# A change to a kernel

A Trainium2 kernel in Tile. Each change is traced through the code before it is run; then its result is given, and at the end why.

## The inputs

From the reference program:

~~~python
D_MODEL = 2048
BATCH = 1
SEQ = 512
DEPTH = 2
PLE_DIM = 256
FOX_HEADS = 16
FOX_HEAD_DIM = 64
FOX_W = FOX_HEADS * FOX_HEAD_DIM
Q_BLOCK = 128
RWKV_HEADS = 16
RWKV_HEAD_SIZE = 64
RWKV_W = RWKV_HEADS * RWKV_HEAD_SIZE
RWKV_DECAY_LORA = 64
RWKV_ICLR_LORA = 64
RWKV_SHIFT_COLS = 3 * RWKV_W + RWKV_DECAY_LORA + RWKV_ICLR_LORA
AB_COLS = 4 * FOX_W + FOX_HEADS + RWKV_SHIFT_COLS + RWKV_W
AB_OUT = FOX_W + RWKV_W
GMLP_W = D_MODEL
GMLP_GROUPS = 16
GMLP_GROUP_CH = GMLP_W // GMLP_GROUPS
GMLP_CHUNK = 128
C_COLS = 3 * GMLP_W
N_AB_LAYERS = (DEPTH + 1) // 2
N_C_LAYERS = DEPTH // 2
RMS_EPS = 1e-6
LN_EPS = 1e-5
RWKV_GN_EPS = 64e-5
kernel_name = 'hybrid_fox_rwkv7_gmlp_sandwich_ple'
_drawn_inputs = setup_inputs
def setup_inputs(seed: int = 0) -> dict:
    key = jax.random.key(seed)
    ks = iter(jax.random.split(key, 40))
    nrm = lambda shape, scale: scale * jax.random.normal(next(ks), shape, jnp.float32)
    uni = lambda shape, lo, hi: jax.random.uniform(next(ks), shape, jnp.float32, lo, hi)
    E, C = N_AB_LAYERS, N_C_LAYERS
    return {
        'x': nrm((BATCH, SEQ, D_MODEL), 1.0),
        'p': nrm((DEPTH, BATCH, SEQ, PLE_DIM), 1.0),
        'norm_pre': 1.0 + nrm((DEPTH, D_MODEL), 0.02),
        'norm_post': 1.0 + nrm((DEPTH, D_MODEL), 0.02),
        'ab_w_in': nrm((E, D_MODEL, AB_COLS), D_MODEL ** -0.5),
        'fox_f_bias': uni((E, FOX_HEADS), 1.0, 5.0),
        'rwkv_mu': uni((E, RWKV_SHIFT_COLS), 0.0, 1.0),
        'rwkv_w0': uni((E, RWKV_W), -6.0, 1.0),
        'rwkv_w2': nrm((E, RWKV_DECAY_LORA, RWKV_W), 0.1),
        'rwkv_a0': nrm((E, RWKV_W), 0.1),
        'rwkv_a2': nrm((E, RWKV_ICLR_LORA, RWKV_W), 0.1),
        'rwkv_k_k': 0.85 + nrm((E, RWKV_W), 0.05),
        'rwkv_k_a': 1.0 + nrm((E, RWKV_W), 0.05),
        'rwkv_r_k': nrm((E, RWKV_HEADS, RWKV_HEAD_SIZE), 0.1),
        'rwkv_ln_g': 1.0 + nrm((E, RWKV_W), 0.02),
        'rwkv_ln_b': nrm((E, RWKV_W), 0.02),
        'ab_w_out': nrm((E, AB_OUT, D_MODEL), AB_OUT ** -0.5),
        'c_w_in': nrm((C, D_MODEL, C_COLS), D_MODEL ** -0.5),
        'c_ln_g': 1.0 + nrm((C, GMLP_W), 0.02),
        'c_ln_b': nrm((C, GMLP_W), 0.02),
        'c_w_s': nrm((C, GMLP_GROUPS, GMLP_CHUNK, GMLP_CHUNK), GMLP_CHUNK ** -0.5),
        'c_b_s': 1.0 + nrm((C, GMLP_GROUPS, GMLP_CHUNK), 0.01),
        'c_w_out': nrm((C, GMLP_W, D_MODEL), GMLP_W ** -0.5),
        'ple_w_proj': nrm((DEPTH, PLE_DIM, D_MODEL), PLE_DIM ** -0.5),
        'ple_w_gate': nrm((DEPTH, D_MODEL, D_MODEL), D_MODEL ** -0.5),
    }
def setup_inputs(seed=0):
    import zlib
    import numpy as np
    out = dict(_drawn_inputs(seed))
    spreads = {}
    factors = {'norm_post': 3.005,
     'rwkv_ln_g': 3.903,
     'rwkv_ln_b': 3.858,
     'c_ln_g': 8.0,
     'c_ln_b': 8.0,
     'c_b_s': 8.0}
    for name, (base, spread) in spreads.items():
        noise = np.random.default_rng([zlib.crc32(name.encode()), seed]).standard_normal(out[name].shape)
        drawn = base * np.exp(spread * noise) if base else spread * noise
        out[name] = __import__('jax').numpy.asarray(drawn.astype(out[name].dtype))
    for name, factor in factors.items():
        out[name] = (out[name] * factor).astype(out[name].dtype)
    return out
~~~

## The kernel

This version passes the check below. Parts that the changes do not touch are left out, as marked.

~~~python
# ... lines 1 to 5 stand in the diff
from concourse.masks import make_identity
F32 = mybir.dt.float32
F32R = mybir.dt.float32r
AF = mybir.ActivationFunctionType
ALU = mybir.AluOpType
AX = mybir.AxisListType
PSUM = bass.MemoryType.PSUM
P = 128
T = 512
D = 2048
KT = D // P
HP = 100000
GC = 4
# ... lines 19 to 23 left out
LNSET = "natural_log_exp_and_others"
C_Q, C_K, C_V, C_FA, C_GA = 0, 1024, 2048, 3072, 3088
C_R, C_RK, C_RV, C_LO, C_GB = 4112, 5136, 6160, 7184, 7312
C_GATES = [C_GA + n * P for n in range(8)] + [C_GB + n * P for n in range(8)]
AHEAD = C_GATES[:2:-1] + [C_V + n * P for n in range(8)]
# ... lines 29 to 31 left out
even = lambda n, first, last: [WIN * (first + (last - first) * k / (n - 1)) for k in range(n)]
# ... lines 33 to 35 left out
PREP = even(11, 1.3, 1.78)
PREP1 = even(11, 0.0, 0.24)
OPS = even(4, 1.83, 1.97), even(4, 0.06, 0.28)
OPS1 = even(4, 0.27, 0.38), even(4, 0.42, 0.56)
HEAD = even(2, 0.03, 0.18), even(2, 0.4, 0.6)
HEAD1 = even(2, 0.41, 0.48), even(2, 0.6, 0.7)
TOKENS = [1.03 * WIN], [0.02 * WIN]
WARM = 12
BLOCKS = [slice(n, n + 32) for n in range(0, P, 32)]
# ... lines 45 to 51 stand in the diff
}
def f(ap):
    return ap.bitcast(F32)
class Net:
    def __init__(self, tc, ins, out):
        self.tc = tc
        self.nc = tc.nc
        self.i = ins
# ... lines 60 to 62 left out
    def nm(self, s):
        self.n += 1
        return f"{s}_{self.n}"
    def t(self, pool, shape, tag, dt=F32, bufs=None):
        if bufs is None:
            bufs = BUFS.get(tag)
        if bufs is None:
            return pool.tile(shape, dt, tag=tag, name=self.nm(tag))
        return pool.tile(shape, dt, tag=tag, name=self.nm(tag), bufs=bufs)
# ... lines 72 to 74 left out
    def constants(self, cp, sp):
        nc, i = self.nc, self.i
        self.ident = self.t(cp, [P, P], "ident")
        make_identity(nc, self.ident)
        self.ones = self.t(cp, [P, P], "ones")
        nc.vector.memset(self.ones, 1.0)
        self.epsc = self.t(cp, [P, 4], "epsc")
        for j, v in enumerate((RMS_EPS, LN_EPS, GN_EPS, 1.0)):
            nc.vector.memset(self.epsc[:, j : j + 1], v)
        self.cols = {}
    def columns(self, n, cp, sp, ps, tag):
# ... lines 86 to 102 left out
        pt = self.t(ps, [P, 512], tag)
        nc.tensor.transpose(pt[:, :rows], st[:rows, :], self.ident[:rows, :rows])
        ct = self.t(cp, [P, rows], f"col{rows}")
        nc.vector.tensor_copy(ct, pt[:, :rows])
        o = 0
        for name, r in grp:
            self.cols[name] = ct[:, o : o + r]
            o += r
    def stream(self, wap, c0, n, kts, gen):
        nc = self.nc
        per = 512 // n if n >= P else 4
        rawk = min(2 * per, len(kts))
        for r0 in range(0, len(kts), rawk):
            raw = self.t(self.wraw, [P, 1024], "raw")
            rv = raw[:, : rawk * n].rearrange("p (k c) -> p k c", c=n)
            k0 = kts[r0]
            nc.sync.dma_start(
                rv, wap[k0 * P : (k0 + rawk) * P, c0 : c0 + n].rearrange("(k p) c -> p k c", p=P)
            )
            for s in range(0, rawk, per):
                m = min(per, rawk - s)
# ... lines 124 to 139 stand in the diff
            self.beat()
        return acc
    def weave(self, side):
        for _, step in self.side:
            step()
        self.side, self.beats = list(side), 0
    def beat(self):
        self.beats += 1
        while self.side and self.side[0][0] <= self.beats:
            self.side.pop(0)[1]()
    def led(self, gen, nk, pre):
        for k in range(nk):
            if pre is not None:
                pre(k)
            yield next(gen)
    def dense_tm(self, wap, c0, n, xhi, xlo, ps, tag="mm", pre=None):
        nc = self.nc
        nk = KT if pre is not None else len(xhi)
        accs = [self.t(ps, [P, T], tag) for _ in range(4)]
        for k, hi, lo in self.led(self.stream(wap, c0, n, list(range(nk)), None), nk, pre):
            for m in range(4):
                xh = xhi[k][:, m * P : (m + 1) * P]
                xl = xlo[k][:, m * P : (m + 1) * P]
                nc.tensor.matmul(accs[m][:, :n], xh, hi, start=(k == 0), stop=False)
                nc.tensor.matmul(accs[m][:, :n], xh, lo, start=False, stop=False)
                nc.tensor.matmul(accs[m][:, :n], xl, hi, start=False, stop=(k == nk - 1))
        return accs
    def split(self, src, scale, hi, lo):
        nc = self.nc
        nc.scalar.activation(hi, src, AF.Copy, scale=scale)
        return nc.vector.scalar_tensor_tensor(lo, src, scale, f(hi), ALU.mult, ALU.subtract)
# ... lines 171 to 183 left out
        for pp in BLOCKS:
# ... lines 185 to 205 left out
        same = self.same = {}
# ... lines 207 to 221 left out
        nc, same = self.nc, self.same
# ... lines 223 to 229 left out
        hi = self.t(pool, [P, T], tag + "h", F32R)
        lo = self.t(pool, [P, T], tag + "l", F32R)
# ... lines 232 to 236 left out
        acc = self.t(ps, [P, T], "pp")
        for j, part in enumerate(parts):
            nc.tensor.matmul(acc, mat, part, start=(j == 0), stop=(j == 1))
        return acc
    def lora_w(self, pr, wp):
        nc = self.nc
        for q, name in enumerate(("rwkv_w2", "rwkv_a2")):
            src = self.t(wp, [P, P], f"w2a2{q}")
# ... lines 245 to 251 left out
        acc = self.t(ps, [P, T], "pp")
# ... lines 253 to 255 left out
    def ln_exp(self, x, src, pre, post, after=None):
# ... lines 257 to 270 left out
        nc.scalar.activation(out, acc, AF.Copy, scale=om)
# ... lines 272 to 274 left out
    def rwkv_prep(self, pr, st, wp, ps):
# ... lines 276 to 282 left out
        nc.scalar.activation(sg, pz, AF.Sigmoid, bias=col("rwkv_w0"))
# ... lines 284 to 286 left out
        last = nc.scalar.activation(a, pa, AF.Sigmoid, bias=col("rwkv_a0"))
# ... lines 288 to 329 left out
    def rwkv_ops(self, st, h, wp):
# ... lines 331 to 337 left out
        for q in range(2):
            pp = slice(q * 64, q * 64 + 64)
# ... lines 340 to 351 left out
    def rwkv_head(self, st, h, wp, ps):
# ... lines 353 to 358 left out
        AT, A32, off, flip = (x[:, h * GC : h * GC + GC] for x in st["hd"])
# ... lines 360 to 366 left out
        for n, pp in enumerate(BLOCKS):
# ... lines 368 to 402 left out
        for a, src in enumerate((slice(0, 64), slice(64, 128))):
# ... lines 404 to 409 left out
    def rwkv_inverse(self, st, wp, ps):
# ... lines 411 to 414 left out
        diag = [(pp, pp) for pp in BLOCKS]
# ... lines 416 to 450 left out
        for pp in BLOCKS:
# ... lines 452 to 496 left out
    def rwkv_fin(self, pr, st, wp, ps):
# ... lines 498 to 509 left out
        rs = self.t(wp, [P, T], "gn")
        self.ln_exp(rs, pv, dict(bias=self.epsc[:, 2:3]), -0.5)
# ... lines 512 to 520 left out
        nc.gpsimd.tensor_tensor(Yt, Yt, bv, ALU.add)
        nc.sync.dma_start(self.yd[pr], Yt)
        yield
    def rwkv_all(self, dense, first, wp, ps):
        nc, tc = self.nc, self.tc
        sts = {}
        def start(pr):
# ... lines 528 to 531 left out
            for c0, m, dst in ((C_RK, 8, st["k"]), (C_R, 0, st["r"]), (C_RV, 16, st["v"])):
                acc = first.pop(0) if first else dense(c0 + pr * P)
                with tc.high_priority(HP):
                    self.shifted(acc, m + pr, dst, wp)
        def ahead():
            c0 = AHEAD[len(self.ahead)]
            acc = dense(c0)
            y = self.t(self.wsp, [P, T], "wlo")
            nc.scalar.copy(y, acc)
            self.ahead[c0] = self.gd[len(self.ahead)]
            nc.sync.dma_start(self.ahead[c0], y)
        prep = lambda pr: self.rwkv_prep(pr, sts[pr], wp, ps)
        ops = lambda pr, h: self.rwkv_ops(sts[pr], h, wp)
        head = lambda pr, h: self.rwkv_head(sts[pr], h, wp, ps)
        tokens = lambda pr, h: self.rwkv_tokens(sts[pr], h, wp, ps)
        inverse = lambda pr: self.rwkv_inverse(sts[pr], wp, ps)
        chain = lambda pr, h: self.rwkv_chain(sts[pr], h, wp, ps)
        fin = lambda pr: self.rwkv_fin(pr, sts[pr], wp, ps)
# ... lines 550 to 556 stand in the diff
            lead.append((at, lambda gen=gen: [0 for _ in gen]))
        self.weave(lead)
        start(1)
        for _ in range(EARLY[0]):
            ahead()
        todo = []
        def put(pr, n, step):
            todo.append((1 + 2 * WIN * pr + n, step))
        def run(pr, make, *args_places):
            *args, places = args_places
            gen = []
            def step():
                if not gen:
                    gen.append(make(*args))
                next(gen[0], None)
            for n in places:
                put(pr, n, step)
            put(pr, places[-1], lambda: [0 for _ in gen[0]])
# ... lines 575 to 579 left out
        for pr in range(8):
# ... lines 581 to 584 left out
            if pr > 0:
                run(pr, fin, pr - 1, FIN)
            if pr < 7:
                if pr == 0:
                    run(pr, prep, 1, PREP1)
                    run(pr, ops, 1, 0, OPS1[0])
                run(pr, ops, pr + 1, 1, OPS[1] if pr else OPS1[1])
                for h in range(NG):
                    run(pr, head, pr + 1, h, (HEAD if pr else HEAD1)[h])
                run(pr, inverse, pr + 1, STAGE)
                run(pr, tokens, pr + 1, 0, TOKENS[0])
            if pr < 6:
                run(pr, prep, pr + 2, PREP)
                run(pr, ops, pr + 2, 0, OPS[0])
        self.weave(sorted(todo, key=lambda x: x[0]))
        for pr, n in enumerate(BESIDE):
            if pr < 6:
# ... lines 602 to 612 stand in the diff
        raw = self.t(self.wraw, [P, 1024], "raw")[:, : KT * H].rearrange("p (k c) -> p k c", c=H)
        nc.sync.dma_start(raw, W[:, C_FA : C_FA + H].rearrange("(k p) c -> p k c", p=P))
        parts = []
        for k in (slice(0, KT // 2), slice(KT // 2, KT)):
            both = self.t(self.wsp, [P, 512], "whi", F32R)[:, : KT // 2 * 3 * H]
            v = both.rearrange("p (k a c) -> p k a c", a=3, c=H)
            with self.tc.high_priority(self.wpri):
                for j in range(2):
                    nc.scalar.copy(v[:, :, j], raw[:, k])
                nc.vector.tensor_tensor(v[:, :, 2], raw[:, k], f(v[:, :, 0]), ALU.subtract)
            parts += [both[:, j * 3 * H : (j + 1) * 3 * H] for j in range(KT // 2)]
        acc = self.t(ps, [P, T], "mm")
        for k in range(KT):
            nc.tensor.matmul(acc[0 : 3 * H], parts[k], xhi[k], start=(k == 0), stop=(k == KT - 1))
            if k < KT - 1:
                nc.tensor.matmul(acc[0:H], parts[k][:, 0:H], xlo[k], start=False, stop=False)
            if k == KT - 2:
                nc.tensor.matmul(acc[0:H], parts[k + 1][:, 0:H], xlo[k + 1], start=False, stop=False)
        fb = self.t(cp, [H, 1], "fb")
        nc.sync.dma_start(fb, i["fox_f_bias"].rearrange("a h -> h a"))
        z = self.t(wp, [P, T], "s")[0:H]
        nc.vector.tensor_copy(z, acc[0:H])
        nc.vector.tensor_tensor(z, z, acc[2 * H : 3 * H], ALU.add)
        e = self.t(wp, [P, T], "bt")[0:H]
        nc.scalar.activation(e, z, AF.Abs, bias=fb)
        nc.scalar.activation(e, e, AF.Exp, scale=-1.0)
        nc.scalar.activation(e, e, AF.Ln, bias=self.epsc[0:H, 3:4])
        nc.vector.tensor_scalar(z, z, fb, 0.0, ALU.add, ALU.min)
        nc.vector.tensor_tensor(z, z, e, ALU.subtract)
        one = self.t(wp, [P, T], "vt2")[0:H]
# ... lines 643 to 659 stand in the diff
        for q, own in enumerate(halves):
            nc.scalar.copy(Q[q][own], acc[own])
            nc.vector.tensor_tensor(Q[q][halves[1 - q]], acc[own], f(Q[q][own]), ALU.subtract)
        acc = ak()
        for q, own in enumerate(halves):
            for pp in halves:
                nc.scalar.copy(KH[q][pp], acc[own])
            for pp in halves:
                nc.vector.tensor_tensor(KL[q][pp], acc[own], f(KH[q][own]), ALU.subtract)
        vT = self.t(wp, [P, T], "vT")
        if cols[2] in self.ahead:
            nc.sync.dma_start(vT, self.ahead[cols[2]])
        else:
            nc.scalar.copy(vT, av())
        def tokens():
            pv = self.t(ps, [P, 4, P], self.tm())
            for m in range(4):
                nc.tensor.transpose(pv[:, m, :], vT[:, m * P : (m + 1) * P], self.ident)
            for q in range(2):
                v4 = V[q].rearrange("p (m t) -> p m t", t=P)
                src = pv[:, :, q * 64 : q * 64 + 64]
                nc.scalar.copy(v4[:, :, 0:64], src)
                nc.vector.tensor_tensor(v4[:, :, 64:128], src, f(v4[:, :, 0:64]), ALU.subtract)
        return (Q, KH, KL, V), tokens
    def fox_pair(self, pr, ld, y, scale, wp, ps):
        ld, tokens = ld
        GAP, FS, FT, FV, FW = (n * scale for n in FOX)
        side = [(FW, tokens)]
        for q, head in enumerate(zip(*ld)):
            st = {}
            for b in range(4):
                n = 4 * q + b
                side.append((GAP * n + FS, lambda st=st, b=b, q=q, head=head: self.fox_scores(2 * pr + q, b, st, head, wp, ps)))
                side.append((GAP * n + FT, lambda st=st, b=b: self.fox_probs(b, st, wp, ps)))
            side.append((GAP * n + FV, lambda st=st, q=q, head=head: self.fox_values(q, st, head, y, ps)))
        return sorted(side, key=lambda x: x[0])
    def fox_scores(self, h, b, st, head, wp, ps):
        nc = self.nc
        Q, KH, KL, _ = head
# ... lines 699 to 702 left out
        W = (b + 1) * P
# ... lines 704 to 724 left out
    def fox_probs(self, b, st, wp, ps):
        nc = self.nc
        s, W = st["s", b], (b + 1) * P
        pt = self.t(ps, [P, T], self.tm())
# ... lines 729 to 731 left out
        hi, lo = (x[:, 0 : b + 1, b, :] for x in st["PT"])
# ... lines 733 to 747 left out
    def row_rstd(self, acc, dst, after):
        n = acc.shape[0]
        self.ln_exp(dst, acc, dict(bias=self.epsc[0:n, 0:1], scale=1.0 / D), -0.5, after)
    def ple_x(self, layer, dp, ps):
# ... lines 752 to 755 left out
        for j in range(2):
            pt = self.t(ps, [P, T], "mm")
            for m in range(4):
                nc.tensor.transpose(pt[:, m * P : (m + 1) * P], pt_in[:, m, j * P : (j + 1) * P], self.ident)
            hi = self.t(dp, [P, T], f"phi{j}", F32R)
            lo = self.t(dp, [P, T], f"plo{j}", F32R)
            nc.scalar.copy(hi, pt)
            nc.vector.tensor_tensor(lo, pt, f(hi), ALU.subtract)
            his.append(hi)
            los.append(lo)
        return his, los
    def slot(self, kind, n, dt=F32R):
        pool = self.xp if kind == "xl" else self.ya
        return self.t(pool, [P, T], f"{kind}{n}", dt)
# ... lines 770 to 773 left out
    def x_pair(self, n):
        return self.xh(n), self.slot("xl", n)
    def finish(self, src, hi, lo):
        nc = self.nc
        nc.scalar.copy(hi, src)
        nc.vector.tensor_tensor(lo, src, f(hi), ALU.subtract)
    def gated(self, n, t, wp, tag, place):
        g = self.t(wp, [P, T], tag)
        self.nc.vector.tensor_tensor(g, self.y[n], t, ALU.mult)
# ... lines 783 to 795 stand in the diff
                    nc.tensor.matmul(accs[j], hi[:, js], xhi[k], start=(k == 0), stop=False)
                    nc.tensor.matmul(accs[j], hi[:, js], xlo[k], start=False, stop=False)
                    nc.tensor.matmul(accs[j], lo[:, js], xhi[k], start=False, stop=(k == nk - 1))
# ... lines 799 to 810 stand in the diff
            early(n)
        next(filler)
        with tc.high_priority(HP):
            pt = self.t(ps, [P, T], "mm")
            nc.tensor.matmul(pt, self.ones, accq, start=True, stop=True)
            self.row_rstd(pt, self.rstdB, last)
# ... lines 817 to 824 stand in the diff
            out[0].append(hi)
            out[1].append(lo)
        return update
    def run(self):
        tc = self.tc
        with ExitStack() as ctx:
            pool = lambda name, bufs: ctx.enter_context(tc.tile_pool(name=name, bufs=bufs))
# ... lines 832 to 838 stand in the diff
            self.fd = self.t(dp, [16, T], "fd")
# ... lines 840 to 846 stand in the diff
    def rest(self, cp):
        nc, tc, i = self.nc, self.tc, self.i
        npre, npost = self.cols["norm_pre"], self.cols["norm_post"]
        with ExitStack() as ctx:
# ... lines 851 to 863 stand in the diff
                    for n, acc in self.dense_all(i["ple_w_proj"][0], 0, self.pops, ps, 4):
                        pj.append(self.slot("yh", n, F32))
                        nc.scalar.copy(pj[n], acc)
                        if n == 3:
# ... lines 868 to 874 stand in the diff
                sg = self.t(wp, [P, T], "sg")
                after = nc.scalar.activation(sg, acc, AF.Sigmoid)
                nc.vector.tensor_tensor(sg, sg, pj[n], ALU.mult)
                nc.vector.tensor_tensor(h[n], h[n], sg, ALU.add)
                accq = self.add_sq(accq, h[n], n, wp)
                hi, lo = self.slot("yh", n), self.slot("yl", n)
                self.split(h[n], npre[:, 16 + n : 17 + n], hi, lo)
                cops[0].append(hi)
                cops[1].append(lo)
            yops = self.layer_c(cp, cops, accq, after, wp, ps)
            with ExitStack() as c2:
                pp = c2.enter_context(tc.tile_pool(name="pp1", bufs=1))
                pj, ops = [], ([], [])
                def early(n):
                    if n == 8:
                        self.pops = self.ple_x(1, pp, ps)
                def filler():
                    phi, plo = self.pops
                    for g in range(4):
                        accs = self.dense_tm(i["ple_w_proj"][1], g * T, T, phi, plo, ps)
                        for m in range(4):
                            pj.append(self.slot("yh", g * 4 + m, F32))
                            nc.scalar.copy(pj[-1], accs[m])
                        if g == 0:
                            yield
                update = self.post_norm(
                    i["c_w_out"][0], npost[:, 16:32], yops, "yl", h, ops,
                    wp, ps, early, filler(),
                )
                res = [None] * KT
                def tokens(g):
                    for m in range(4):
                        pt = self.t(ps, [P, T], "mm")
# ... lines 908 to 913 left out
                for c0, n in [(g * T, T) for g in range(3)] + [(3 * T + c, T // 2) for c in (0, T // 2)]:
# ... lines 915 to 917 left out
                    accs = self.dense_tm(i["ple_w_gate"][1], c0, n, *ops, ps, pre=None if g else update)
# ... lines 919 to 927 left out
    def add_sq(self, accq, src, n, wp):
# ... lines 929 to 935 left out
        eng = nc.vector if n == KT - 1 else nc.gpsimd
        eng.tensor_tensor(accq, accq, sq, ALU.add)
        return accq
    def layer_c(self, cp, ops, accq, after, wp, ps):
        nc, tc, i = self.nc, self.tc, self.i
        W = i["c_w_in"][0]
        xhi, xlo = ops
        first = self.dense_tm(W, D, T, xhi, xlo, ps)
        pt = self.t(ps, [P, T], "mm")
        nc.tensor.matmul(pt, self.ones, accq, start=True, stop=True)
# ... lines 946 to 952 left out
        with ExitStack() as c2:
            vp = c2.enter_context(tc.tile_pool(name="vp", bufs=1))
            st = self.t(vp, [P, 4, 4, 6], "bst")
            for g in range(4):
                accs = self.dense_tm(W, D + g * T, T, xhi, xlo, ps) if g else first
                self.xh(4 * g, F32)
                v.append(self.xhb)
                for m in range(4):
                    vs = v[g][:, m, :]
                    last = nc.scalar.activation(vs, accs[m], AF.Gelu, scale=rc[:, m, 0:1])
# ... lines 963 to 975 left out
            for g in range(KT):
# ... lines 977 to 984 left out
                row = lambda j: bc[:, j : j + 1, :].broadcast_to([P, 4, P])
# ... lines 986 to 1005 left out
                def mix(g=g, u=u, w2=w2, vh=vh, vl=vl, bs=row(2)[:, 0:2]):
                    y.append(self.slot("xl", g, F32))
                    y3 = y[g].rearrange("p (m t) -> p m t", t=P)
                    for m in (0, 2):
# ... lines 1010 to 1017 left out
                        nc.vector.tensor_tensor(ym, pm[:, :, 0], bs, ALU.add)
                        nc.vector.tensor_tensor(ym, ym, pm[:, :, 1], ALU.add)
                    nc.gpsimd.tensor_tensor(y[g], y[g], u, ALU.mult)
            yops, self.y = ([], []), y
            for n in range(KT):
                acc = self.dense_fm(W, 2 * D + n * P, xhi, xlo, ps)
# ... lines 1024 to 1026 left out
                nc.vector.tensor_tensor(t, acc, self.rstdB, ALU.mult)
                nc.scalar.activation(t, t, AF.Silu)
                hi, lo = self.gated(n, t, wp, "sq", self.x_pair)
                yops[0].append(hi)
                yops[1].append(lo)
        return yops
    def enter(self, W, xhi, xlo, rc, xs, cp, ps):
        nc, tc, i = self.nc, self.tc, self.i
        with tc.high_priority(9 * HP):
            self.constants(cp, xs)
            first = nc.scalar.preload_act_table_set(LNSET)
        xt = [self.t(xs, [P, D], f"xt{m}", bufs=1) for m in range(4)]
        with tc.high_priority(8 * HP):
            for m in range(3):
                nc.sync.dma_start(xt[m], i["x"][0, m * P : (m + 1) * P, :])
            idle = self.t(ps, [P, T], "pp")
            for _ in range(WARM):
                nc.tensor.matmul(idle[:, :P], self.ones, self.ones, start=True, stop=True)
            self.columns(0, cp, xs, ps, "mm")
            nc.sync.dma_start(xt[3], i["x"][0, 3 * P : T, :])
# ... lines 1047 to 1080 stand in the diff
            hi, lo = (self.t(xs, [P, D], f"xt{m}", F32R, bufs=1) for m in range(2))
            for q in range(4):
                nc.sync.dma_start(
                    raw[:, q, :].rearrange("p (k c) -> p k c", c=P),
                    W[4 * q * P : (4 * q + 4) * P, c0 : c0 + P].rearrange("(k p) c -> p k c", p=P),
# ... lines 1086 to 1127 stand in the diff
        self.wpri, self.weng = WPRI, nc.vector
        return accs
    def layer_ab(self, cp, pool):
        nc, tc, i = self.nc, self.tc, self.i
        W = i["ab_w_in"][0]
        psA = tc.tile_pool(name="psA", bufs=2, space=PSUM)
        ps = psA.__enter__()
        xhi, xlo = [], []
        dense = lambda c0: self.dense_fm(W, c0, xhi, xlo, ps)
        with ExitStack() as ctx:
            rc = ctx.enter_context(tc.tile_pool(name="rc", bufs=1))
            with tc.tile_pool(name="xs", bufs=2) as xs:
                lo, *first = self.enter(W, xhi, xlo, rc, xs, cp, ps)
            rw = ctx.enter_context(tc.tile_pool(name="rw", bufs=1))
            LO = self.t(rw, [P, T], "a")
            self.shifted(lo, 24, LO, rw)
            nc.scalar.activation(LO[0:64], LO[0:64], AF.Tanh)
            self.LOp = [self.t(rc, [P, T], f"LOp{q}", F32R) for q in range(2)]
            for q, tl in enumerate(self.LOp):
                own, oth = (slice(x * 64, x * 64 + 64) for x in (q, 1 - q))
                nc.scalar.copy(tl[own], LO[own])
                nc.vector.tensor_tensor(tl[oth], LO[own], f(tl[own]), ALU.subtract)
            self.rwkv_all(dense, first, rw, ps)
        self.weng = nc.vector
        self.ya = pool("ya", 1)
        for n in range(16):
            self.y[n] = self.slot("yl", n, F32)
# ... lines 1155 to 1178 stand in the diff
    "rwkv_a0", "rwkv_a2", "rwkv_k_k", "rwkv_k_a", "rwkv_r_k", "rwkv_ln_g", "rwkv_ln_b", "ab_w_out",
    "c_w_in", "c_ln_g", "c_ln_b", "c_w_s", "c_b_s", "c_w_out", "ple_w_proj", "ple_w_gate",
]
def kernel(**inputs):
    import numpy as _np
    import concourse.bacc as _bacc
    from concourse.bass_utils import run_bass_kernel_spmd as _run
    nc = _bacc.Bacc("TRN2", target_bir_lowering=False, num_devices=1)
    arrays, args = {}, {}
    for name in _INS:
        a = _np.ascontiguousarray(inputs[name])
        arrays[f"in_{name}_dram"] = a
        args[name] = nc.dram_tensor(
            f"in_{name}_dram", a.shape, mybir.dt.from_np(a.dtype), kind="ExternalInput"
        ).ap()
    out = nc.dram_tensor("out_0_dram", (1, T, D), F32, kind="ExternalOutput").ap()
    with tile.TileContext(nc) as tc:
        Net(tc, args, out).run()
    r = _run(nc, [arrays], core_ids=[0])
    return r.results[0]["out_0_dram"]
~~~

## The check

Each version is built for the chip and then run in the instruction-level simulator with its race detector on. The run must end, and the outputs must be finite and agree with the reference within bounds. A version can fail by a data race, a semaphore race, a deadlock, NaN or inf, wrong values, a read of memory that it has not written, or a refusal by the build. The simulator fills memory that was never written with NaN and refuses most reads of bytes that still belong to an earlier tile. Tile gives a tile its slot at its first write; tiles of one tag take their slots in the order in which the code first writes them, while other ready work may be reordered; a deadlock over slots is found when the kernel is built. The race detector takes semaphore waits and drains, with what follows from them, as order. Queue order serves between TensorE's matmuls and transposes, except in the row-tile case below; on another engine it does not order a compute instruction's write after an earlier compute instruction's read, whatever the distance. It also counts as data races, when nothing orders them, two engines on one PSUM bank and 32-partition quadrant, reads included; two matmuls from different row tiles of one tiling mode into one bank and quadrant; and two Pool instructions in which different Q7 cores both read or both write the same 16 partitions, the cores being counted from each operand's start partition. A wait on an engine's compute instruction covers its earlier compute instructions. Most reads of SBUF or PSUM bytes last written under another tensor's name are refused, padding included.

## Change 1, to the kernel above

~~~diff
--- before.py
+++ after.py
@@ -1,5 +1,5 @@
 import math
-from contextlib import ExitStack
+from contextlib import ExitStack, nullcontext
 import concourse.bass as bass
 import concourse.tile as tile
 from concourse import mybir
@@ -45,7 +45,7 @@
 WPRI = HP + HP // 2
 CPRI = 60
 SPRI = 80
-FOX = 5, 2, 8.25, 12.5, 3
+FOX = 5, 4, 11.5, 15.5, 5
 BUFS = {
     "r": 2, "k": 2, "v": 3, "rkb": 3, "Pd": 1, "PC": 3, "GR": 4, "AM": 1, "BKt": 2, "SV": 2,
     "UV": 2, "pp": 1, "g": 1, "Bs": 2, "AT": 1, "X": 1, "R": 1, "T": 1, "Yt": 2, "tm0": 1, "tm1": 1,
@@ -124,16 +124,18 @@
                 hi = self.t(self.wsp, [P, 512], "whi", F32R)
                 lo = self.t(self.wsp, [P, 512], "wlo", F32R)
                 src = raw[:, s * n : (s + m) * n]
-                with self.tc.high_priority(self.wpri):
+                with self.tc.high_priority(self.wpri), self.behind():
                     nc.scalar.copy(hi[:, : m * n], src)
                     self.weng.tensor_tensor(lo[:, : m * n], src, f(hi[:, : m * n]), ALU.subtract)
                 for j in range(m):
                     yield r0 + s + j, hi[:, j * n : (j + 1) * n], lo[:, j * n : (j + 1) * n]
-    def dense_fm(self, wap, c0, xhi, xlo, ps):
+    def behind(self):
+        return self.tc.issue_after(self.gate_ins) if self.gate_ins else nullcontext()
+    def dense_fm(self, wap, c0, xhi, xlo, ps, kts=None):
         nc = self.nc
         nk = len(xhi)
         acc = self.t(ps, [P, T], "mm")
-        for k, hi, lo in self.stream(wap, c0, P, list(range(nk)), None):
+        for k, hi, lo in self.stream(wap, c0, P, kts or list(range(nk)), None):
             nc.tensor.matmul(acc, hi, xhi[k], start=(k == 0), stop=False)
             nc.tensor.matmul(acc, hi, xlo[k], start=False, stop=False)
             nc.tensor.matmul(acc, lo, xhi[k], start=False, stop=(k == nk - 1))
@@ -550,7 +552,7 @@
         start(0)
         lead, at = [], 0.5
         gens = prep(0), ops(0, 0), ops(0, 1), head(0, 0), head(0, 1), inverse(0), tokens(0, 0)
-        for gen, n, pace in zip(gens, (11, 4, 4, 2, 2, 10, 1), (1.5, 1.2, 1.2, 2, 2, 2.6, 2)):
+        for gen, n, pace in zip(gens, (11, 4, 4, 2, 2, 10, 1), (1.3, 1, 1, 3.5, 3.5, 2.4, 2)):
             for _ in range(n):
                 lead.append((at, lambda gen=gen: next(gen, None)))
                 at += pace
@@ -602,11 +604,11 @@
                 start(pr + 2)
             for _ in range(n):
                 ahead()
-        self.weave([])
-        with tc.high_priority(HP):
-            list(fin(7))
+        end = fin(7)
+        self.weave([(2 + 3.5 * j, lambda: next(end, None)) for j in range(8)])
         for _ in range(EARLY[1]):
             ahead()
+        self.weave([])
     def fox_setup(self, W, xhi, xlo, cp, wp, ps):
         nc, i = self.nc, self.i
         H = 16
@@ -643,17 +645,19 @@
         nc.vector.memset(one, 1.0)
         c = self.t(wp, [P, T], "vT")[0:H]
         nc.vector.tensor_tensor_scan(c, one, z, 0.0, ALU.mult, ALU.add)
+        yield
         pt = self.t(ps, [P, 4, H], self.tm())
         for m in range(4):
             nc.tensor.transpose(pt[:, m, :], c[:, m * P : (m + 1) * P], self.ident[0:H, 0:H])
         self.c8 = self.t(cp, [P, 4, H], "c8")
         nc.vector.tensor_scalar(self.c8, pt, 8.0, None, ALU.mult)
-        nc.vector.tensor_scalar(z, c, -8.0, None, ALU.mult)
+        self.fox_ready = nc.vector.tensor_scalar(z, c, -8.0, None, ALU.mult)
         nc.sync.dma_start(self.fd, z)
+        yield
     def fox_load(self, pr, cols, dense, wp, ps):
         nc = self.nc
         aq, ak, av = [lambda c=c: dense(c) for c in cols]
-        place = lambda j: self.slot("yh", pr % 2 * 8 + j)
+        place = lambda j: self.slot("yh", (1 - pr % 2) * 8 + j)
         Q, KH, KL, V = ([place(2 * j + q) for q in range(2)] for j in range(4))
         halves = [slice(0, 64), slice(64, 128)]
         acc = aq()
@@ -783,13 +787,13 @@
         hi, lo = place(n)
         self.finish(g, hi, lo)
         return hi, lo
-    def dense_all(self, wap, c0, ops, ps, wide=1, pre=None):
+    def dense_all(self, wap, c0, ops, ps, wide=1, pre=None, kts=None):
         nc = self.nc
         xhi, xlo = ops
         nk = KT if pre is not None else len(xhi)
         for g in range(wide):
             accs = [self.t(ps, [P, T], "mm") for _ in range(4)]
-            src = self.stream(wap, c0 + g * T, T, list(range(nk)), None)
+            src = self.stream(wap, c0 + g * T, T, kts or list(range(nk)), None)
             for k, hi, lo in self.led(src, nk, None if g else pre):
                 for j in range(4):
                     js = slice(j * P, (j + 1) * P)
@@ -799,12 +803,12 @@
             for j in range(4):
                 yield g * 4 + j, accs[j]
         for n in range(4 * wide, KT):
-            yield n, self.dense_fm(wap, c0 + n * P, xhi, xlo, ps)
-    def post_norm(self, wap, gname, ops, place, h, out, wp, ps, early, filler):
+            yield n, self.dense_fm(wap, c0 + n * P, xhi, xlo, ps, kts)
+    def post_norm(self, wap, gname, ops, place, h, out, wp, ps, early, filler, kts=None):
         nc, tc = self.nc, self.tc
         gcol = lambda n: gname[:, n : n + 1]
         accq, y2 = None, []
-        for n, acc in self.dense_all(wap, 0, ops, ps, 3):
+        for n, acc in self.dense_all(wap, 0, ops, ps, 3, None, kts):
             accq = self.add_sq(accq, acc, n, wp)
             y2.append(self.slot(place, n, F32))
             last = nc.scalar.activation(y2[n], acc, AF.Copy, scale=gcol(n))
@@ -817,8 +821,7 @@
         for _ in filler:
             pass
         def update(n):
-            eng = nc.gpsimd if n % 2 else nc.vector
-            eng.tensor_tensor(y2[n], y2[n], self.rstdB, ALU.mult)
+            nc.vector.tensor_tensor(y2[n], y2[n], self.rstdB, ALU.mult)
             nc.vector.tensor_tensor(h[n], h[n], y2[n], ALU.add)
             hi, lo = self.x_pair(n)
             self.finish(h[n], hi, lo)
@@ -832,7 +835,6 @@
             cp, xp = pool("cp", 1), pool("xp", 1)
             self.wraw, self.wsp = pool("wraw", 2), pool("wsp", 4)
             self.xp = xp
-            self.rstdB = self.t(cp, [P, T], "rstdB")
             dp = ctx.enter_context(tc.tile_pool(name="dp", bufs=1, space=bass.MemoryType.DRAM))
             self.yd = [self.t(dp, [P, T], f"yd{n}") for n in range(8)]
             self.gd = [self.t(dp, [P, T], f"gd{n}") for n in range(len(AHEAD))]
@@ -840,7 +842,7 @@
             self.xd = self.t(dp, [P, KT, T], "xd")
             self.ahead = {}
             self.weng = tc.nc.vector
-            self.side, self.beats = [], 0
+            self.side, self.beats, self.gate_ins = [], 0, None
             self.y = [None] * 16
             self.layer_ab(cp, pool)
             self.rest(cp)
@@ -851,13 +853,13 @@
             pool = lambda name, bufs, **k: ctx.enter_context(tc.tile_pool(name=name, bufs=bufs, **k))
             ps = pool("psB", 8, space=PSUM)
             hp, wp = pool("hp", 1), pool("wp", 2)
+            self.rstdB = self.t(cp, [P, T], "rstdB")
             h = [self.t(hp, [P, T], f"h{n}") for n in range(KT)]
-            for n in range(KT):
-                nc.sync.dma_start(h[n], self.xd[:, n, :])
             with ExitStack() as c2:
                 pp = c2.enter_context(tc.tile_pool(name="pp0", bufs=1))
                 pj, ops = [], ([], [])
                 def early(n):
+                    nc.sync.dma_start(h[n], self.xd[:, n, :])
                     if n == 8:
                         self.pops = self.ple_x(0, pp, ps)
                 def filler():
@@ -868,7 +870,7 @@
                             yield
                 update = self.post_norm(
                     i["ab_w_out"][0], npost[:, 0:16], self.yops, "xl", h, ops,
-                    wp, ps, early, filler(),
+                    wp, ps, early, filler(), self.ykts,
                 )
             accq, cops = None, ([], [])
             for n, acc in self.dense_all(i["ple_w_gate"][0], 0, ops, ps, 3, update):
@@ -1047,34 +1049,82 @@
         gpre = self.cols["norm_pre"]
         H = D // 2
         xT = self.t(xs, [P, KT, T], "xT", bufs=1)
+        rB = self.t(xs, [P, T], "rB", bufs=1)
         ss, rs = self.t(xs, [P, 4, 2], "ss"), self.t(xs, [P, 4], "rs")
-        with tc.high_priority(4 * HP), tc.issue_after(first.ins):
-            pr = self.t(ps, [P, T], "pp")
-            for m in range(4):
-                ms = slice(m * P, (m + 1) * P)
-                with tc.high_priority(HP):
-                    junk = self.t(xs, [P, H], "junk", bufs=1)
-                    nc.scalar.activation(junk, xt[m][:, 0:H], AF.Square, accum_out=ss[:, m, 0:1])
-                    junk = self.t(xs, [P, H], "junkv", bufs=1)
-                    nc.vector.tensor_tensor_reduce(
-                        junk, xt[m][:, H:D], xt[m][:, H:D], 1.0, 0.0, ALU.mult, ALU.add, ss[:, m, 1:2]
-                    )
-                    nc.vector.tensor_tensor(ss[:, m, 0:1], ss[:, m, 0:1], ss[:, m, 1:2], ALU.add)
-                    self.row_rstd(ss[:, m, 0:1], rs[:, m : m + 1], None)
-                    diag = self.t(xs, [P, P], "diag", bufs=1)
-                    nc.vector.tensor_scalar(diag, self.ident, rs[:, m : m + 1], None, ALU.mult)
-                for q in range(4):
-                    pt = self.t(ps, [P, T], ("tm0", "tm1", "ch", "g")[q])
-                    for e in range(4):
-                        k = 4 * q + e
-                        nc.tensor.transpose(
-                            pt[:, e * P : (e + 1) * P], xt[m][:, k * P : (k + 1) * P], self.ident
-                        )
-                    eng = nc.vector.tensor_copy if q % 2 else nc.scalar.copy
-                    eng(xT[:, 4 * q : 4 * q + 4, ms], pt.rearrange("p (e t) -> p e t", t=P))
-                nc.tensor.matmul(pr[:, ms], self.ones, diag, start=True, stop=True)
-            rB = self.t(xs, [P, T], "rB", bufs=1)
-            nc.scalar.copy(rB, pr)
+        last = {}
+        def turn(eng, op, *args, **kw):
+            with ExitStack() as c:
+                if eng in last:
+                    c.enter_context(tc.issue_after(last[eng].ins))
+                last[eng] = op(*args, **kw)
+        def squares(m):
+            junk = self.t(xs, [P, H], "junk", bufs=1)
+            turn("act", nc.scalar.activation, junk, xt[m][:, 0:H], AF.Square, accum_out=ss[:, m, 0:1])
+            junk = self.t(xs, [P, H], "junkv", bufs=1)
+            turn(
+                "dve", nc.vector.tensor_tensor_reduce,
+                junk, xt[m][:, H:D], xt[m][:, H:D], 1.0, 0.0, ALU.mult, ALU.add, ss[:, m, 1:2],
+            )
+            turn("dve", nc.vector.tensor_tensor, ss[:, m, 0:1], ss[:, m, 0:1], ss[:, m, 1:2], ALU.add)
+        def rstd(m):
+            r = rs[:, m : m + 1]
+            turn("act", nc.scalar.activation, r, ss[:, m, 0:1], AF.Ln, bias=self.epsc[:, 0:1], scale=1.0 / D)
+            turn("act", nc.scalar.activation, r, r, AF.Exp, scale=-0.5)
+        def diagonal(m):
+            diag.append(self.t(xs, [P, P], "diag"))
+            turn("dve", nc.vector.tensor_scalar, diag[m], self.ident, rs[:, m : m + 1], None, ALU.mult)
+        def row(m):
+            turn("pe", nc.tensor.matmul, pr[:, m * P : (m + 1) * P], self.ones, diag[m], start=True, stop=True)
+        def flip(m):
+            for q in range(4):
+                pts[m, q] = pt = self.t(ps, [P, T], ("tm0", "tm1", "ch", "g")[q])
+                for e in range(4):
+                    k = 4 * q + e
+                    turn("pe", nc.tensor.transpose, pt[:, e * P : (e + 1) * P], xt[m][:, k * P : (k + 1) * P], self.ident)
+        def out(m, q):
+            op = ("act", nc.scalar.copy), ("dve", nc.vector.tensor_copy)
+            src = pts.pop((m, q)).rearrange("p (e t) -> p e t", t=P)
+            turn(*op[q % 2], xT[:, 4 * q : 4 * q + 4, m * P : (m + 1) * P], src)
+        pts, diag, pr = {}, [], self.t(ps, [P, T], "pp")
+        last["act"] = first
+        with tc.high_priority(4 * HP):
+            squares(0)
+            flip(0)
+            rstd(0)
+            out(0, 0)
+            out(0, 1)
+            squares(1)
+            diagonal(0)
+            out(0, 2)
+            out(0, 3)
+            rstd(1)
+            flip(1)
+            out(1, 0)
+            out(1, 1)
+            diagonal(1)
+            squares(2)
+            out(1, 2)
+            out(1, 3)
+            rstd(2)
+            row(0)
+            row(1)
+            flip(2)
+            squares(3)
+            diagonal(2)
+            out(2, 0)
+            out(2, 1)
+            rstd(3)
+            diagonal(3)
+            out(2, 2)
+            out(2, 3)
+            row(2)
+            flip(3)
+            row(3)
+            out(3, 0)
+            turn("act", nc.scalar.copy, rB, pr)
+            out(3, 1)
+            out(3, 2)
+            out(3, 3)
         self.wpri, self.weng = 0, nc.vector
         def whole(c0):
             raw = self.t(self.xp, [P, 4, T], "xh3", F32)
@@ -1086,42 +1136,44 @@
                 )
             def parts(q):
                 s = slice(q * T, (q + 1) * T)
-                nc.scalar.copy(hi[:, s], raw[:, q])
-                nc.vector.tensor_tensor(lo[:, s], raw[:, q], f(hi[:, s]), ALU.subtract)
+                with self.behind():
+                    nc.scalar.copy(hi[:, s], raw[:, q])
+                    nc.vector.tensor_tensor(lo[:, s], raw[:, q], f(hi[:, s]), ALU.subtract)
             parts(0)
             for k in range(KT):
                 if k % 4 == 1 and k < 12:
                     parts(k // 4 + 1)
                 ks = slice(k * P, (k + 1) * P)
                 yield k, hi[:, ks], lo[:, ks]
+        def pre(k):
+            xn = self.t(xs, [P, H], ("junk", "junkv")[k % 2], bufs=1)[:, :T]
+            scaled = nc.vector.tensor_tensor(xn, xT[:, k, :], rB, ALU.mult)
+            hi, lo = self.x_pair(k)
+            end = self.split(xn, gpre[:, k : k + 1], hi, lo)
+            xhi.append(hi)
+            xlo.append(lo)
+            return scaled, end
+        accs = [self.t(ps, [P, T], tag) for tag in ("ch", "ch", "pp")]
+        with tc.high_priority(4 * HP):
+            xn, _ = pre(0)
         srcs = [self.stream(W, c0, P, list(range(KT)), None) for c0 in (C_LO, C_RK)] + [whole(C_R)]
+        self.gate_ins = xn.ins
         with tc.high_priority(3 * HP):
             heads = [next(src) for src in srcs]
-        def pre(k):
-            xn = self.t(xs, [P, H], ("junk", "junkv")[k % 2], bufs=1)[:, :T]
-            eng = nc.vector
-            eng.tensor_tensor(xn, xT[:, k, :], rB, ALU.mult)
-            hi, lo = self.x_pair(k)
-            last = self.split(xn, gpre[:, k : k + 1], hi, lo)
-            xhi.append(hi)
-            xlo.append(lo)
-            return last
-        accs = [self.t(ps, [P, T], tag) for tag in ("mm", "mm", "ch")]
-        with tc.high_priority(4 * HP):
-            pre(0)
+        self.gate_ins = None
         for j in range(KT):
             if j + 1 < KT:
-                last = pre(j + 1)
+                _, end = pre(j + 1)
             for q, acc in enumerate(accs):
                 k, hi, lo = next(srcs[q]) if j else heads[q]
                 nc.tensor.matmul(acc, hi, xhi[k], start=(k == 0), stop=False)
                 nc.tensor.matmul(acc, hi, xlo[k], start=False, stop=False)
                 nc.tensor.matmul(acc, lo, xhi[k], start=False, stop=(k == KT - 1))
             if j == 9:
-                with tc.issue_after(last.ins):
+                with tc.issue_after(end.ins):
                     self.columns(1, cp, xs, ps, "tm0")
                     self.rwkv_consts(rc, xs)
-        with tc.issue_after(last.ins):
+        with tc.issue_after(end.ins):
             self.levels(rc)
         for q in range(4):
             nc.sync.dma_start(self.xd[:, 4 * q : 4 * q + 4, :], xT[:, 4 * q : 4 * q + 4, :])
@@ -1155,24 +1207,49 @@
             if n >= 8:
                 nc.sync.dma_start(self.y[n], self.yd[n - 8])
         with tc.tile_pool(name="fc", bufs=1) as fc, tc.tile_pool(name="fw", bufs=2) as fw:
-            self.fox_setup(W, xhi, xlo, fc, fw, ps)
+            setup = self.fox_setup(W, xhi, xlo, fc, fw, ps)
+            next(setup)
+            self.weave([(14, lambda: next(setup))])
+            self.ykts = [*range(8, 16), *range(8)]
+            gz = {}
+            def load(n):
+                gz[n] = self.t(fw, [P, T], "gz")
+                nc.sync.dma_start(gz[n], self.ahead[C_GATES[n]])
+            def gate(n):
+                z, th = gz.pop(n), self.t(fw, [P, T], "th")
+                with tc.issue_after(self.fox_ready.ins):
+                    nc.scalar.activation(th, z, AF.Tanh, scale=0.5)
+                nc.vector.scalar_tensor_tensor(self.y[n], z, 0.5, self.y[n], ALU.mult, ALU.mult)
+                nc.vector.scalar_tensor_tensor(self.y[n], th, 1.0, self.y[n], ALU.add, ALU.mult)
+            def operand(n):
+                hi = self.slot("yh", n)
+                lo = self.slot("yl", (n - 1) % 16) if self.yops[0] else self.t(cp, [P, T], "rstdB", F32R)
+                self.finish(self.y[n], hi, lo)
+                for part, ops in zip((hi, lo), self.yops):
+                    ops.append(part)
+            self.yops = ([], [])
+            turn = [], [8, 9, 10], [11, 12, 13], [14, 15], [], [3], [4], [5, 6]
             for pr in range(8):
                 cols = [c + pr * P for c in (C_Q, C_K, C_V)]
                 ld = self.fox_load(pr, cols, dense, fw, ps)
-                left = 3 if pr == 7 else sum(c + P not in self.ahead for c in cols)
-                self.weave(self.fox_pair(pr, ld, self.y[pr], left / 3, fw, ps))
-            self.yops = ([], [])
-            for n in range(16):
-                t = self.t(fw, [P, T], "vT")
-                if C_GATES[n] in self.ahead:
-                    nc.sync.dma_start(t, self.ahead[C_GATES[n]])
-                    nc.scalar.activation(t, t, AF.Silu)
-                else:
-                    nc.scalar.activation(t, dense(C_GATES[n]), AF.Silu)
-                hi, lo = self.gated(n, t, fw, "vt2", lambda n: (self.slot("yh", n), self.slot("yl", n)))
-                self.yops[0].append(hi)
-                self.yops[1].append(lo)
+                left = 2 if pr == 7 else sum(c + P not in self.ahead for c in cols)
+                side = self.fox_pair(pr, ld, self.y[pr], left / 3, fw, ps)
+                for j, n in enumerate(turn[pr]):
+                    side += [(1 + 9 * j, lambda n=n: load(n)), (8 + 9 * j, lambda n=n: gate(n))]
+                if pr == 7:
+                    side += [(4 + 3 * j, lambda n=n: operand(n)) for j, n in enumerate(range(8, 16))]
+                self.weave(sorted(side, key=lambda x: x[0]))
+            load(7)
+            for n in range(3):
+                acc = dense(C_GATES[n])
+                gz[n] = self.t(fw, [P, T], "gz")
+                with tc.high_priority(HP):
+                    nc.scalar.copy(gz[n], acc)
+                gate(n)
             self.weave([])
+            gate(7)
+            for n in range(8):
+                operand(n)
         psA.__exit__(None, None, None)
 _INS = [
     "x", "p", "norm_pre", "norm_post", "ab_w_in", "fox_f_bias", "rwkv_mu", "rwkv_w0", "rwkv_w2",
~~~

### Trace

1. Hunks in order.
- Import of `nullcontext`.
- `FOX` timings change.
- `stream` wraps its split in `behind()`. `dense_fm`, `dense_all` and `post_norm` gain `kts`.
- The lead paces change.
- `fin(7)` is woven over eight places instead of run at once.
- `fox_setup` becomes a generator and records `self.fox_ready`.
- `fox_load` swaps its halves of the `yh` tags.
- `update` runs only on VectorE.
- `rstdB` moves from `run` to `rest`, and `h[n]` loads move into `early`.
- `enter` gets a hand-ordered prologue: `turn`, two `diag` slots, and accumulators in PSUM tags `ch`, `ch`, `pp`.
- The tail of `layer_ab` gets `load`, `gate`, `operand`, with SBUF tags `gz` and `th` in `fw` (bufs 2), and the order `ykts`.

2. `kts`. With `n`=512, `per`=1 and `rawk`=2: `r0`=0 gives `k0`=8 (rows of tiles 8, 9), `r0`=6 gives 14, `r0`=8 gives 0, `r0`=14 gives 6. With `n`=128, `rawk`=8: `k0`=8, then 0. Both runs stay contiguous. `stream` yields the position 0..15, so `start=(k == 0)` falls on the first. `yops` is appended in order 8..15, then 0..7, so position 0 holds operand 8. The pairing is right.

3. PSUM in `enter`. The tags are `mm` 2, `ch` 2 (no entry in `BUFS`, psA default), `pp` 1, `g` 1, `tm0` 1, `tm1` 1, making 8 banks. Can the fixed orders block? PE order: flip0, flip1, row0, row1, flip2, row2, flip3, row3. ScalarE order: squares0, rstd0, out(0,0), squares1, out(0,2), rstd1, out(1,0), squares2, out(1,2), rstd2, squares3, out(2,0), rstd3, out(2,2), out(3,0), rB, out(3,2). VectorE has add0, out(0,1), add1, diag0, out(0,3), out(1,1), diag1, add2, out(1,3), add3, diag2, out(2,1), diag3, out(2,3), out(3,1), out(3,3). flip1 needs only out(0,0), out(0,1) and out(0,3) of the out(0,*) set. diag2 needs row0, which follows flip1, and diag3 needs row1. rB needs row3, after flip3, whose `tm0`, `tm1` and `g` slots out(2,0), out(2,1) and out(2,3) free. No cycle appears.

4. `pr` receives four `start=True` matmuls in one bank. The Trainium skill's page on PSUM says that such a matmul clears the bank's written-bits but not its data. Each column group is written once, so columns 0..383 keep their values when row3 runs. `accs[2]` takes the `pp` bank after `rB` has read `pr`. The `ch` pair takes banks after out(2,2) and out(3,2). The `first` list is then used by `start(0)` through `shifted`, in the order RK, R.

5. `rstdB`. The first `operand(8)` finds `self.yops[0]` empty and takes tag `rstdB` of `cp` for its `lo`. Its last read is in the `dense_all` of `ab_w_out`. The later `self.rstdB` is first written by `row_rstd`, after that loop. One slot suffices.

6. `operand` slots. `operand(9)` writes `yl8`, whose old tile `self.y[8]` was last read by `operand(8)`. `operand(15)` writes `yl14`, `operand(0)` writes `yl15`, `operand(7)` writes `yl6`. Each predecessor is finished. Pair 7 uses `yh0..7` through `(1 - pr % 2) * 8`. Operands 8..15 use `yh8..15`, last held by pair 6, whose side list is flushed by `weave` before pair 7's is set. Operands 0..7 follow `self.weave([])`.

7. `fox_setup`. Its second part runs at beat 14 of the Q projection of pair 0. Any gate comes at pair 1 or later, so `self.fox_ready` exists, and `c8` is written before `fox_scores`, because the next `weave` flushes. The number of yields in `rwkv_fin` is left out, so whether eight steps finish it is not visible.

8. `gz` at pair 1. The side holds load 8 at beat 1, gate 8 at 8, load 9 at 10, gate 9 at 17, load 10 at 19, gate 10 at 26. At most one `gz` tile is live. Pairs 2 and 3 have the same rhythm, and pairs 5 and 6 have one each.

9. `gz` at pair 7. Do two slots still serve? `turn[7]` is `[5, 6]`: load 5 at 1, gate 5 at 8, load 6 at 10, gate 6 at 17. `self.weave(sorted(side...))` sets `beats` to 0. Then the code runs `load(7)`, writing `gz` tile A. Its last reader is `gate(7)`, after `self.weave([])`.
`dense(C_GATES[0])` makes 16 beats, as `self.beat()` stands inside the k loop. Beat 1 writes B for gate 5, beat 8 traces gate 5, beat 10 writes C for gate 6 in B's slot. Beat 16 ends the dense with gate 6 still not traced.
Next come `gz[n] = self.t(fw, [P, T], "gz")` and `nc.scalar.copy(gz[n], acc)`, tile D for gate 0. A and C hold both slots (`gz` has no `BUFS` entry, `fw` has bufs=2).

10. Could reordering let gate 6 run ahead and free C? Gate 6 reads C in `nc.scalar.activation(th, z, AF.Tanh, scale=0.5)`, writing its own `th` tile. But `gate(0)` is traced right after D's copy, at beat 16, and gate 6 at beat 17 inside the next dense. The `th` tag order is th(5), th(0), th(6), th(1), th(2), th(7). First writes within a tag follow code order, so th(6) cannot be written before th(0). Now th(0) reads D, D waits for C or A, C's release waits for the Tanh into th(6), and that waits for th(0). A's release waits for th(7), which is later still. The ring is D → C → th(6) → th(0) → D.

11. Can priority, or two `th` slots, break the ring? `high_priority(HP)` on the copy changes ranking, not slot count. The ring rests on the order of first writes, so a second `th` slot does not help. `issue_after(self.fox_ready.ins)` refers to an old VectorE instruction and adds no exit. Dropping the Python name by `gz.pop(n)` releases nothing early, since release depends on all accessors.

12. Remaining places. The `h[n]` load in `early(n)` precedes `update`'s read of `h[n]`, and `xd` was written in `enter`. `behind()` adds only same-engine edges to the VectorE instruction of `pre(0)`, whose inputs do not depend on the streams' splits. Gate 3 at pair 5, gate 4 at pair 6 and gates 5, 6 at pair 7 each follow the flush that completes their `y`.

13. Weighing. The one fault found is the slot ring over `gz` and `th` at pair 7. It follows from fixed beat counts (10, 16, 17), two slots, and the order within a tag, on every schedule. The prologue, operand rotation and permuted contraction held. The forecast is that the build should stop while placing slots, with the copy into gate 0's `gz` tile unable to proceed.

Verdict before the run: it deadlocks (chance of passing: 7 in 100).

### Result

The version deadlocked.

~~~text
DeadlockException: Deadlock detected!
Tile yl3_2611_12778 (needed by I-12780, InstTensorTensor from kernel.py::783) is waiting for a slot of tag 'yl3' of pool 'ya' (bufs=1); all of that tag's slots are held by yl3_1665_9236.
Tile gz_2538_12480 (needed by I-12481, InstTensorCopy from kernel.py::1247) is waiting for a slot of tag 'gz' of pool 'fw' (bufs=2); all of that tag's slots are held by gz_2468_12259, gz_2510_12393.
Tile yl2_2609_12774 (needed by I-12776, InstTensorTensor from kernel.py::783) is waiting for a slot of tag 'yl2' of pool 'ya' (bufs=1); all of that tag's slots are held by yl2_1664_9235.
Tile yl4_2613_12782 (needed by I-12784, InstTensorTensor from kernel.py::783) is waiting for a slot of tag 'yl4' of pool 'ya' (bufs=1); all of that tag's slots are held by yl4_1666_9237.
Tile mm_2587_12671 (needed by I-12678, InstMatmult from kernel.py::139) is waiting for a slot of tag 'mm' of pool 'psA' (bufs=2); all of that tag's slots are held by mm_2469_12261, mm_2540_12486.
Tile whi_2640_12831 (needed by I-12833, InstTensorCopy from kernel.py::128) is waiting for a slot of tag 'whi' of pool 'wsp' (bufs=4); all of that tag's slots are held by whi_2589_12674, whi_2592_12701, whi_2595_12719, whi_2597_12735.
Tile raw_2649_12897 (needed by I-12898, InstDMACopy from kernel.py::119) is waiting for a slot of tag 'raw' of pool 'wraw' (bufs=2); all of that tag's slots are held by raw_2639_12829, raw_2644_12863.
If the tiles on a line above must be live at the same time, raise bufs= for their tag or give some of them another tag.
  line 1272, in kernel: with tile.TileContext(nc) as tc:
~~~

## Trying a fix

Steps 9 and 10 found this. On the gz line, gz_2538 is D, held up by gz_2468 (A, load(7)) and gz_2510 (C). The yl, mm, whi and raw lines wait downstream. A repair must keep A from holding a gz slot across the dense loop.

~~~diff
--- before.py
+++ after.py
@@ -1240,5 +1240,4 @@
                     side += [(4 + 3 * j, lambda n=n: operand(n)) for j, n in enumerate(range(8, 16))]
                 self.weave(sorted(side, key=lambda x: x[0]))
-            load(7)
             for n in range(3):
                 acc = dense(C_GATES[n])
@@ -1248,4 +1247,5 @@
                 gate(n)
             self.weave([])
+            load(7)
             gate(7)
             for n in range(8):
~~~

The gz order becomes 5, 6, 0, 1, 2, 7. Gate 0 takes the slot of gate 5, traced at beat 8; gate 1 takes that of gate 0 or of gate 6, the latter traced at beat 17, before its dense ends at 32. Each wait then points to an earlier reader, and the th order 5, 0, 6, 1, 2, 7 closes no ring. No tile is added. What remains is a fault in code that the deadlock kept from running, such as wrong values or a race. Chance of passing: 87 in 100.

The patched version passed the check.

The run confirms that the patched version builds and passes, though it was not run on a chip. The patch cures the ring by asking for gate 7's tile last. It gives up the early load of gate 7, which may now start only after the dense loop's `gz` tiles have taken their slots. A third `gz` slot, if SBUF has room, would be another place to mend: A could then stay live while D takes the slot of gate 5. So the try's sentence that a repair must keep A out of the dense loop is too strict. The third slot was not run. The diff moves one line, `load(7)`.

## Why change 1 failed

Tile keeps the first writes within a tag in code order, and a slot is free again only after every accessor of its tile. That is the stated behaviour of Tile. The message names `gz` but not `th`, so the `th` link comes from that order.

Before the change the closing loop took one `vT` tile per gate and consumed it in the same pass. No gate loads were woven in by beats, so no gate tile was held across a dense.

The build stops while ordering, so no program exists.

The trace in hindsight. Steps 9 and 10 decided it, and they hold. The `th` link stays inferred from the order rule. The patched version leaves the `th` order as it was and passes, which fits step 9, where A and C hold both slots: the ring needed the extra `gz` holder as well as the `th` order.

The patched version keeps the prologue of `enter`, so its pass supports step 3. Step 7 left open whether eight steps finish `rwkv_fin`, since its lines are left out; the pass suggests that they do. No second fault showed. Step 1 says too much of `update`: its multiply now always runs on VectorE, but the `finish` that it calls still copies on ScalarE. The forecast does not rest on that.

To carry over. When loads and their consumers are woven by beat counts around direct calls that use the same tag, list the tiles live at each direct call. If they fill the slots, check whether freeing every one of them waits for the tile that the call asks for, through its data or through the order of first writes of another tag, here `th` behind `gz`.
